# A change to a kernel

A Trainium2 kernel in raw Bass for eight cores. Each change is traced through the code before it is run; then its result is given, and at the end why.

## The inputs

From the reference program:

~~~python
D_MODEL = 1024
BATCH = 8
SEQ = 2048
DEPTH = 1
DEC_BATCH = 128
DEC_SEQ = 1
PAST_LEN = 16384
PAGE_SIZE = 128
N_META = 16
POOL_WIDTH = D_MODEL // 2
POOL_WINDOWS = (2, 4, 8, 16)
POOL_GROUPS = len(POOL_WINDOWS)
POOL_GROUP = POOL_WIDTH // POOL_GROUPS
POOL_MAXW = max(POOL_WINDOWS)
POOL_BUF = POOL_MAXW - 1
HG_HEADS = 4
HG_WIDTH = D_MODEL // 2
HG_DK = 128
HG_DV = HG_WIDTH // HG_HEADS
HG_KTOT = HG_HEADS * HG_DK
HG_CHUNK = 64
D_FF = 4 * D_MODEL
EPS = 1e-6
SPLITS = (POOL_WIDTH, HG_KTOT, HG_KTOT, HG_WIDTH, HG_WIDTH, D_MODEL, D_MODEL)
N_IN = sum(SPLITS)
kernel_name = 'hybrid_pool_hgrn2_meta_decoder_step'
def setup_inputs(seed: int = 0) -> dict:
    key = jax.random.key(seed)
    ks = jax.random.split(key, 20)
    nrm = jax.random.normal
    f32 = jnp.float32
    return {
        'x_prompt': nrm(ks[0], (BATCH, SEQ, D_MODEL), f32),
        'x_sample': nrm(ks[1], (DEC_BATCH, DEC_SEQ, D_MODEL), f32),
        'state_pool': nrm(ks[2], (DEPTH, DEC_BATCH, POOL_BUF, POOL_WIDTH), f32) * 0.5,
        'state_hgrn': nrm(ks[3], (DEPTH, DEC_BATCH, HG_HEADS, HG_DK, HG_DV), f32) * 0.5,
        'meta_tokens': nrm(ks[4], (N_META, D_MODEL), f32),
        'g_mix': 1.0 + 0.02 * nrm(ks[5], (DEPTH, D_MODEL), f32),
        'w_in': nrm(ks[6], (DEPTH, D_MODEL, N_IN), f32) * D_MODEL ** -0.5,
        'w_pool': nrm(ks[7], (DEPTH, POOL_GROUPS, POOL_GROUP, POOL_GROUP), f32) * POOL_GROUP ** -0.5,
        'pool_scale': 1.0 + 0.02 * nrm(ks[8], (DEPTH, POOL_WIDTH), f32),
        'hgrn_lb_logits': 0.5 * nrm(ks[9], (DEPTH + 1, HG_KTOT), f32),
        'g_onorm': 1.0 + 0.02 * nrm(ks[10], (DEPTH, HG_DV), f32),
        'w_a': nrm(ks[11], (DEPTH, POOL_WIDTH, D_MODEL), f32) * POOL_WIDTH ** -0.5,
        'w_b': nrm(ks[12], (DEPTH, HG_WIDTH, D_MODEL), f32) * HG_WIDTH ** -0.5,
        'w_out': nrm(ks[13], (DEPTH, D_MODEL, D_MODEL), f32) * D_MODEL ** -0.5,
        'g_mlp': 1.0 + 0.02 * nrm(ks[14], (DEPTH, D_MODEL), f32),
        'w_up': nrm(ks[15], (DEPTH, D_MODEL, D_FF), f32) * D_MODEL ** -0.5,
        'w_down': nrm(ks[16], (DEPTH, D_FF, D_MODEL), f32) * D_FF ** -0.5,
        'g_final': 1.0 + 0.02 * nrm(ks[17], (D_MODEL,), f32),
    }
~~~

## The kernel

This version passes the check below. Parts that the changes do not touch are left out, as marked.

~~~python
from contextlib import ExitStack
import numpy as np
import concourse.bass as bass
import concourse.mybir as mybir
from concourse.bass_utils import run_bass_kernel_spmd
F32 = mybir.dt.float32
BF16 = mybir.dt.bfloat16
U32 = mybir.dt.uint32
AF = mybir.ActivationFunctionType
ALU = mybir.AluOpType
AXX = mybir.AxisListType.X
EPS = 1e-6
# ... lines 13 to 20 left out
SEMAPHORES = (
    "f_mm", "v_mm", "u_mm", "q_mm", "og_mm", "ga_mm", "ya_mm", "gb_mm", "yb_mm", "o_mm", "x_tr",
    "kt_tr", "A_mm", "U_mm", "O_mm", "ob_tr", "pool_mm", "row_tr", "fold_mm", "so_mm", "sos_tr",
    "up_mm", "down_mm", "ups_mm", "ups_tr",
    "lbs", "exs", "x_sq", "xn", "sf_", "ln_", "ex_", "uext", "q32", "sog", "sga", "sgb", "ktT", "osq", "obT", "h2c",
    "row", "scast", "sosT", "rt", "foldA", "d_yA", "d_sq1", "d_sq2",
    "const", "xn0", "hT", "hB", "scan", "dlt", "kt", "qt", "v_", "sgate", "pstep", "pooled", "hist", "plc", "us_", "plS", "Ev", "AT", "Tst",
# ... lines 28 to 34 stand in the diff
    t = np.arange(128)[None, :]
    psel = np.zeros((128, 4, 8), np.float32)
# ... lines 37 to 42 left out
class Banks:
# ... lines 44 to 51 left out
    def one(self, unit, sem, value):
        b = self.at % self.n
        self.at += 1
        was, self.freed[b] = self.freed[b], (sem, value)
        self.home[unit] = b
        return b, [was] if was else []
# ... lines 58 to 66 left out
def build_program():
    nc = bass.Bass("TRN2", target_bir_lowering=False, dynamic_dma_scratch_size=4096)
    def din(name, shape):
        return nc.dram_tensor(name, shape, F32, kind="ExternalInput").ap()
    def dout(name, shape):
        return nc.dram_tensor(name, shape, F32, kind="ExternalOutput").ap()
# ... lines 73 to 89 left out
    nhp = dout("nhp", [4, 128, 128])
    nps = dout("nps", [16, 15, 512])
# ... lines 92 to 97 stand in the diff
        ps = es.enter_context(nc.psum_tensor("ps", [128, 8, 512], F32))
        S = {n: es.enter_context(nc.semaphore(n)) for n in SEMAPHORES}
# ... lines 100 to 108 left out
        Swdn = [(Sw["gb1"], 32), (S["wa_in"], 32), (S["wb_in"], 32), (Swdn[0], 16), (Swdn[1], 16), (S["wo_in"], 32)]
        Sxs = es.enter_context(nc.semaphore("xs_in"))
        def view(off, n, dt):
            a = arena[:, off // 2:(off + n * (4 if dt == F32 else 2)) // 2]
            return a.bitcast(F32) if dt == F32 else a
# ... lines 114 to 123 left out
        wb = view(take(8192), 4096, BF16).rearrange("p (c n) -> p c n", c=4)
# ... lines 125 to 146 left out
        st = keep(64, F32)
# ... lines 148 to 182 left out
        sog = view(o_sog, 2048, BF16).rearrange("p (t n) -> p t n", t=4)
        o_pt = take(4224)
# ... lines 185 to 191 stand in the diff
        T2 = [view(o_T2 + 2176 * i, 544, F32) for i in range(2)]
        sgb = T2
        o_T3 = take(4 * 2176)
        T3 = [view(o_T3 + 2176 * i, 544, F32) for i in range(4)]
        t2 = T3[0:2]
        osq = [T3[2 + i][:, 0:512] for i in range(2)]
        sga = [keep(544, BF16) for i in range(2)]
# ... lines 199 to 204 stand in the diff
        q32 = T1
        s0 = [view(o_T1 + 2176 * i, 512, F32).rearrange("p (h n) -> p h n", h=4) for i in range(4)]
# ... lines 207 to 239 left out
        def lane(j):
            return slice(32 * j, 32 * j + 32)
        banks = Banks()
# ... lines 243 to 250 left out
        def ci(g, m):
            return 4 * g + m + 1
        def gi(g, m):
            return 8 * g + m + 1
# ... lines 255 to 264 left out
        def bti(k):
            return k + 1
        def hbi(g, t):
            return 4 * g + t + 1
        def hT_of(g):
            return 1 if g == 3 else 0
# ... lines 271 to 276 stand in the diff
            return 544 if g == 0 else 512
        def d0(g):
# ... lines 279 to 287 left out
        def _(h):
            def xt(g, t):
# ... lines 290 to 293 left out
                src = xnsp if t < 0 else xn[t % 2]
# ... lines 295 to 301 left out
                for k in range(8):
                    i = h.transpose(out=o[:, k, 0:rows], in_=src[0:rows, k * 128:(k + 1) * 128], identity=ident_b[0:rows, 0:rows])
                i.then_inc(S["x_tr"], 1)
            def xt_next(g, t):
                b, free = banks.one(("xt", g, t), S["hT"], xi(g, t))
                for f in free:
# ... lines 308 to 313 left out
            def feature(unit, W, m, g, done, sem, value):
                H = hT[g % 2]
                if g == 0:
                    b, free = banks.two(unit, sem, value)
                else:
                    b, free = banks.one(unit, sem, value)
                for f in free:
# ... lines 321 to 329 left out
            def f_unit(g, m):
                if m == 0:
                    h.wait_ge(S["hT"], xi(g, 3))
                feature(("f", g, m), wf[m // 2], m % 2, g, S["f_mm"], S["sf_"], ci(g, m))
            def f_first():
                h.wait_ge(Sw["f"], 16)
                h.wait_ge(S["hT"], 3)
                for half in range(2):
                    for m in range(4):
                        if half == 0 and m == 1:
                            xt(0, 2)
                        if half == 0 and m == 2:
                            h.wait_ge(S["f2_in"], 16)
# ... lines 343 to 351 left out
            def u_unit(g, m):
                if g == 0 and m == 0:
                    h.wait_ge(Sw["u"], 16)
                feature(("u", g, m), wblk[SLOT["u"]], m, g, S["u_mm"], S["uext"], ci(g, m))
            def q_unit(g, m):
                if g == 0 and m == 0:
                    h.wait_ge(Sw["q"], 16)
                feature(("q", g, m), wblk[SLOT["q"]], m, g, S["q_mm"], S["q32"], ci(g, m))
            def ga_unit(g, m):
                if g == 0 and m % 4 == 0:
                    h.wait_ge(Sw[f"ga{m // 4}"], 16)
                feature(("ga", g, m), wblk[SLOT[f"ga{m // 4}"]], m % 4, g, S["ga_mm"], S["sga"], gi(g, m))
            def gb_unit(g, m):
                if g == 0 and m % 4 == 0:
                    h.wait_ge(Sw[f"gb{m // 4}"], 16)
                feature(("gb", g, m), wblk[SLOT[f"gb{m // 4}"]], m % 4, g, S["gb_mm"], S["sgb"], gi(g, m))
            def tokens(unit, W, g, t, done, sem, value):
                H = hT[g % 2]
                c = 0 if t < 0 else base(g) + 128 * t
                b, free = banks.one(unit, sem, value)
                for f in free:
                    h.wait_ge(*f)
                for k in range(8):
                    if t < 0:
                        for j in range(4):
                            i = h.matmul(ps[lane(j), b, 0:128], lhsT=H[:, k, 0:32], rhs=W[:, k, 128 * j:128 * j + 128], start=(k == 0), stop=(k == 7))
# ... lines 378 to 388 left out
            def ya_unit(g, m):
                b, free = banks.one(("ya", g, m), S["ya"], gi(g, m))
                for f in free:
                    h.wait_ge(*f)
                if m == 0:
                    h.wait_ge(S["pooled"], ci(g, 3))
# ... lines 395 to 400 left out
            def yb_unit(g, m):
                b, free = banks.one(("yb", g, m), S["t2"], gi(g, m))
# ... lines 403 to 413 stand in the diff
                h.wait_ge(S["Tst"], 17)
# ... lines 415 to 418 left out
                i.then_inc(S["ya_mm"], 1)
# ... lines 420 to 429 stand in the diff
                    h.wait_ge(S["mrg"], 33)
# ... lines 431 to 435 left out
            def o_unit(g, t, half):
                rows = 128
                b, free = banks.one(("o", g, t, half), S["oadd"], gi(g, 2 * t + half))
                for f in free:
                    h.wait_ge(*f)
                if g == 0 and t == 0 and half == 0:
                    h.wait_ge(S["wo_in"], 16)
                for k in range(8):
                    if t == 0 and half == 0:
                        h.wait_ge(S["mrg"], gi(g, k))
                    i = h.matmul(ps[0:rows, b, :], lhsT=mT[:, k, 128 * t:128 * t + rows], rhs=wo[:, k, half * 512:(half + 1) * 512], start=(k == 0), stop=(k == 7))
                i.then_inc(S["o_mm"], 1)
            def o_first():
                to = []
                for half in range(2):
                    b, free = banks.one(("o", 3, 0, half), S["oadd"], gi(3, half))
                    to.append(b)
                    for f in free:
                        h.wait_ge(*f)
                for ks in (range(6), range(6, 8)):
                    for half in range(2):
                        for k in ks:
                            if half == 0:
                                h.wait_ge(S["mrg"], gi(3, k))
# ... lines 460 to 473 left out
            def r_a(g, t):
                k = 4 * g + t
                c = 32 + 128 * t
                h.wait_ge(S["kt"], ci(g, 3))
# ... lines 478 to 481 left out
                h.wait_ge(S["qt"], ci(g, 3))
                if k < 2:
                    h.wait_ge(*banks.freed[4 + k])
                if k >= 2:
                    h.wait_ge(S["ob"], obi(k - 2))
# ... lines 487 to 491 left out
            def r_o(g, t):
# ... lines 493 to 505 left out
                if k >= 2:
                    h.wait_ge(S["ob"], obi(k - 2))
# ... lines 508 to 511 left out
                    i = h.matmul(pO(k)[:, n, :], lhsT=qt[:, n, c:c + 128], rhs=Smb[k % 2][:, n, :], start=False, stop=(n == 3))
                i.then_inc(S["O_mm"], 1)
# ... lines 514 to 520 stand in the diff
                for n in range(4):
                    i = h.transpose(out=o[:, n, 0:rows], in_=ob[k % 2][0:rows, n * 128:(n + 1) * 128], identity=ident_b[0:rows, 0:rows])
                i.then_inc(S["ob_tr"], 1)
            def rows_out(src, n):
                b, free = banks.one(("row", n), S["row"], n + 1)
                for f in free:
# ... lines 527 to 531 left out
                for k in range(4):
                    i = h.transpose(out=ps[0:16, b, k * 128:(k + 1) * 128], in_=src[:, k, :], identity=ident_f)
                i.then_inc(S["row_tr"], 1)
            def sample_pool():
                b, free = banks.one("spool", S["plc"], 1)
                for f in free:
                    h.wait_ge(*f)
                h.wait_ge(S["st_in"], 32)
                h.wait_ge(S["pk_in"], 16)
                for gg in range(4):
                    for j in range(2):
                        i = h.matmul(ps[lane(gg), b, j * 128:j * 128 + 128], lhsT=pk[0:120, 256:288], rhs=stp_sb[0:120, j, gg * 128:(gg + 1) * 128], start=True, stop=True)
                i.then_inc(S["pool_mm"], 1)
            def sample_pool_turned():
                b, free = banks.one("spoolT", S["plS"], 4)
                for f in free:
# ... lines 548 to 552 left out
            def fold_wa(gg):
                if gg == 0:
                    h.wait_ge(S["wa_in"], 16)
                    h.wait_ge(S["fold1"], 4)
                for half in range(2):
                    b, free = banks.one(("fold", gg, half), S["foldA" if half else "fold"], gg + 1)
                    for f in free:
                        h.wait_ge(*f)
                    h.matmul(ps[:, b, :], lhsT=wpb[:, gg * 128:(gg + 1) * 128], rhs=wa[:, gg, half * 512:(half + 1) * 512], start=True, stop=True).then_inc(S["fold_mm"], 1)
            def sample_o(b):
                h.wait_ge(S["scast"], b + 1)
                if b % 8 == 0:
                    h.wait_ge(S["ob"], obi(4 * (1 + b // 8) + 3))
# ... lines 566 to 568 left out
            def sample_rows():
                b = 4
                h.wait_ge(S["ob"], obi(14))
# ... lines 572 to 575 left out
            def first_recurrence_and_a():
# ... lines 577 to 590 left out
                rows_out(u_s, 0)
                ga_unit(0, 1)
# ... lines 593 to 599 stand in the diff
                r_o(0, 2)
# ... lines 601 to 607 stand in the diff
                ga_unit(0, 5)
# ... lines 609 to 615 stand in the diff
                ya_unit(0, 6)
                xt_next(1, 1)
            def recurrence_and_a(g):
# ... lines 619 to 626 left out
                r_a(g, 1)
                ga_unit(g, 1)
# ... lines 629 to 642 stand in the diff
                r_o(g, 3)
                ya_unit(g, 4)
# ... lines 645 to 651 stand in the diff
                if g < 3:
                    xt_next(g + 1, 1)
# ... lines 654 to 656 left out
            def b_and_samples(g):
                st = 8 * (g - 1) if g in (1, 2) else None
                gb_unit(g, 0)
                r_p(4 * g + 3)
# ... lines 661 to 668 left out
                if g == 3:
                    r_p(16)
# ... lines 671 to 713 left out
            banks.freed[4:] = [(S["ob"], obi(2)), (S["ob"], obi(3)), (S["Tst"], 5), (S["ktT"], kti(3))]
# ... lines 715 to 743 left out
            def up_unit(g, f):
                W = wblk[f // 4]
                c = (f % 4) * 128
                b, free = banks.one(("up", g, f), S["rt"], un(g, f))
# ... lines 748 to 763 left out
            def up_samples_turned():
                b, free = banks.one("upT", S["aTs"], 1)
# ... lines 766 to 822 left out
        def _(h):
            def x_sq(g, t):
                rows = 32 if t < 0 else 128
                z = 48 if t < 0 else 8 * t
                src = xsp if t < 0 else xr[t]
# ... lines 828 to 834 left out
            def x_n(g, t):
                rows = 32 if t < 0 else 128
                z = 48 if t < 0 else 8 * t
                src = xsp if t < 0 else xr[t]
                h.wait_ge(S["x_rs"], rsi(g, t))
                dst = xnsp if t < 0 else xn[t % 2]
# ... lines 841 to 849 left out
                h.activation(out=dst[0:rows, :], in_=src[0:rows, :], func=AF.Copy, scale=st[0:rows, z + 2:z + 3]).then_inc(S["xn"], 1)
            def f_ev(g, m):
                h.wait_ge(S["f_mm"], ci(g, m))
                if g > 0:
                    h.wait_ge(S["qt"], ci(g - 1, m))
                if g == 1 and m == 0:
                    h.wait_ge(S["row_out"], 16)
# ... lines 857 to 866 left out
            def ln(g, m):
                c = 16 if g == 0 else 32
                h.wait_ge(S["sf_"], ci(g, m))
                if m >= 2:
                    h.wait_ge(S["kt"], ci(g, m - 2))
                elif g > 0:
                    h.wait_ge(S["t2"], gi(g - 1, 7))
# ... lines 874 to 876 left out
            def exps(g, m):
# ... lines 878 to 881 left out
                h.wait_ge(S["dlt"], ci(g, m))
# ... lines 883 to 886 left out
                h.wait_ge(S["exs"], 2 * ci(g, m) - 1)
                h.activation(out=T3[m][:, 32:544], in_=T2[i][:, 32:544], func=AF.Exp).then_inc(S["exs"], 1)
                h.wait_ge(S["exs"], 2 * ci(g, m))
                h.activation(out=T2[i][:, c:544], in_=T2[i][:, c:544], func=AF.Exp, scale=-1.0).then_inc(S["ex_"], 1)
            def v_ev(g, t):
# ... lines 892 to 895 left out
                h.activation(out=v[:, t, :], in_=ps[:, banks.home["v", g, t], :], func=AF.Copy).then_inc(S["v_"], 1)
            def u_ev(g, m):
                h.wait_ge(S["u_mm"], ci(g, m))
                b = banks.home["u", g, m]
                if g == 0:
                    h.activation(out=u_s[:, m, :], in_=ps[:, b, 0:16], func=AF.Copy).then_inc(S["us_"], 1)
                h.activation(out=halves(g, uext[m][:, d0(g):544]), in_=wide(g, b), func=AF.Copy).then_inc(S["uext"], 1)
            def q_ev(g, m):
                h.wait_ge(S["q_mm"], ci(g, m))
                h.wait_ge(S["kt"], ci(g, m))
# ... lines 906 to 909 left out
            def og_ev(g, t):
                h.wait_ge(S["og_mm"], ti(g, t))
                b = banks.home["og", g, t]
                if t < 0:
                    for j in range(4):
                        i = h.activation(out=sog_sp[0:32, 128 * j:128 * j + 128], in_=ps[lane(j), b, 0:128], func=AF.Silu)
                    i.then_inc(S["sog"], 1)
                else:
                    if g > 0:
                        h.wait_ge(S["ob"], obi(4 * (g - 1) + t))
                        h.wait_ge(Shb[2 + t // 2], 64 * g)
                    h.activation(out=sog[:, t, :], in_=ps[:, b, :], func=AF.Silu).then_inc(S["sog"], 1)
            def fold_scale():
                h.wait_ge(S["wp_in"], 16)
                h.wait_ge(S["pk_in"], 16)
                for gg in range(4):
                    h.activation(out=wpb[:, gg * 128:(gg + 1) * 128], in_=wpf[:, gg * 128:(gg + 1) * 128], func=AF.Copy, scale=psc[:, gg:gg + 1]).then_inc(S["fold1"], 1)
            def fold_ev(gg):
                h.wait_ge(S["fold_mm"], 2 * gg + 2)
                h.activation(out=wa[:, gg, 512:1024], in_=ps[:, banks.home["fold", gg, 1], :], func=AF.Copy).then_inc(S["foldA"], 1)
            def ga_ev(g, m):
                h.wait_ge(S["ga_mm"], gi(g, m))
                if m >= 2:
                    h.wait_ge(S["ya"], gi(g, m - 2))
# ... lines 934 to 937 left out
            def gb_ev(g, m):
                h.wait_ge(S["gb_mm"], gi(g, m))
                if m >= 2:
                    h.wait_ge(S["t2"], gi(g, m - 2))
                else:
                    h.wait_ge(S["kt"], ci(g, 3))
# ... lines 944 to 947 left out
            def ktT_ev(k):
# ... lines 949 to 952 left out
                h.activation(out=ktT[k % 2][0:rows], in_=psT[0:rows, 0:4, :], func=AF.Copy).then_inc(S["ktT"], 1)
            def o_sq(k):
                h.wait_ge(S["O_mm"], k + 1)
                if k >= 2:
# ... lines 957 to 968 stand in the diff
                h.wait_ge(S["oadd"], gi(g, 2 * t + 1))
                if t >= 2:
                    h.wait_ge(S["hB"], hbi(g, t - 2))
                elif g < 3:
# ... lines 973 to 976 left out
                h.activation(out=out, in_=src[0:rows, :].rearrange("p (k r j) -> p k r j", k=8, r=4), func=AF.Copy).then_inc(S["h2c"], 1)
            def row_ev(n):
# ... lines 979 to 983 left out
                h.activation(out=row[0:16, :], in_=ps[0:16, banks.home["row", n], :], func=AF.Copy).then_inc(S["row"], 1)
            def sample_cast(b):
# ... lines 986 to 990 left out
                h.activation(out=scast[b % 2], in_=s0[b % 4].rearrange("p h n -> p (h n)"), func=AF.Copy).then_inc(S["scast"], 1)
            def sample_osT(i):
                h.wait_ge(S["so_mm"], 8 * (i + 1))
                src = ps[:, 5, 0:64].rearrange("p (h t) -> p h t", h=4)
                h.activation(out=osT[:, :, 8 * i:8 * i + 8], in_=src[:, :, 8 * i:8 * i + 8], func=AF.Copy).then_inc(S["sosT"], 1)
# ... lines 996 to 999 left out
            def first_recurrence_and_a():
# ... lines 1001 to 1014 left out
                row_ev(0)
# ... lines 1016 to 1028 stand in the diff
                o_sq(3)
# ... lines 1030 to 1036 stand in the diff
                x_n(1, 2)
            def recurrence_and_a(g):
# ... lines 1039 to 1051 left out
                ga_ev(g, 1)
                o_sq(k + 1)
# ... lines 1054 to 1060 stand in the diff
                ga_ev(g, 3)
                o_sq(k + 2)
# ... lines 1063 to 1069 stand in the diff
                ga_ev(g, 5)
                o_sq(k + 3)
# ... lines 1072 to 1078 stand in the diff
                if g == 3:
                    row_ev(1)
                    sample_sq()
            def b_and_samples(g):
                st = 8 * (g - 1) if g in (1, 2) else None
                gb_ev(g, 0)
                obT_ev(4 * g + 3)
# ... lines 1086 to 1095 left out
                if g == 3:
                    obT_ev(16)
# ... lines 1098 to 1110 left out
            h.dma_start(out=pk, in_=pack).then_inc(S["pk_in"], 16)
            h.dma_start(out=xsp[0:16, :], in_=xs).then_inc(S["sp_in"], 16)
            h.dma_start(out=xsp[16:32, :], in_=meta).then_inc(S["sp_in"], 16)
# ... lines 1114 to 1180 left out
            def relu(g, f):
                n = un(g, f)
                h.wait_ge(S["up_mm"], 32 * g + f + 1)
                if n == 1:
                    h.wait_ge(S["row_out"], 32)
# ... lines 1186 to 1241 left out
        def _(h):
# ... lines 1243 to 1249 left out
            def hT_ev(g, t):
# ... lines 1251 to 1253 left out
                h.tensor_tensor(out=hT[g % 2][:, :, c:c + rows], in0=o[:, :, 0:rows], in1=gmix.unsqueeze(2).to_broadcast([128, 8, rows]), op=ALU.mult).then_inc(S["hT"], 1)
            def h2_turn(g, t):
                rows = 128 if t < 4 else 32
                h.wait_ge(S["h2c"], ci(g, t))
                if g < 3 and t == 0:
                    h.wait_ge(S["O_mm"], 4 * g + 4)
                if g < 3 and t == 2:
                    h.wait_ge(S["ob"], obi(4 * g + 3))
# ... lines 1262 to 1275 left out
            def v_ev(g, t):
                h.wait_ge(S["v_mm"], ti(g, t))
                b = banks.home["v", g, t]
                if t < 0:
                    for j in range(4):
                        i = h.tensor_copy(out=v_sp[0:32, 128 * j:128 * j + 128], in_=ps[lane(j), b, 0:128])
# ... lines 1282 to 1284 left out
            def sample_f(m):
                h.wait_ge(S["sf_"], m + 1)
                h.tensor_scalar(out=sk[:, m, :], in0=T1[m][:, 0:16], scalar1=oml[:, m:m + 1], scalar2=None, op0=ALU.mult).then_inc(S["sgate"], 1)
                h.wait_ge(S["sgate"], 2 * m + 1)
                h.tensor_scalar(out=sf[:, m, :], in0=sk[:, m, :], scalar1=-1.0, scalar2=1.0, op0=ALU.mult, op1=ALU.add).then_inc(S["sgate"], 1)
            def scan(g, m):
                c = 16 if g == 0 else 32
                h.wait_ge(S["ln_"], ci(g, m))
                if g > 0 and m < 2:
                    h.wait_ge(S["mrg"], gi(g - 1, 7))
                h.tensor_tensor_scan(out=T3[m][:, c:544], data0=smask[:, c - 16:528], data1=T2[m % 2][:, c:544], initial=0.0, op0=ALU.mult, op1=ALU.add).then_inc(S["scan"], 1)
            def delta(g, m):
# ... lines 1297 to 1299 left out
                h.wait_ge(S["scan"], ci(g, m))
# ... lines 1301 to 1303 left out
            def k_(g, m):
                c = 16 if g == 0 else 32
                h.wait_ge(S["ex_"], ci(g, m))
# ... lines 1307 to 1310 left out
                h.scalar_tensor_tensor(out=kt[:, m, c:544], in0=T1[m][:, c:544], scalar=oml[:, m:m + 1], in1=T2[m % 2][:, c:544], op0=ALU.mult, op1=ALU.mult).then_inc(S["kt"], 1)
            def q_(g, m):
                h.wait_ge(S["q32"], ci(g, m))
                h.wait_ge(S["ex_"], ci(g, m))
# ... lines 1315 to 1318 left out
                h.tensor_tensor(out=qt[:, m, 32:544], in0=q32[m][:, 32:544], in1=T3[m][:, 32:544], op=ALU.mult).then_inc(S["qt"], 1)
            def decay(g):
                h.wait_ge(S["ex_"], ci(g, 3))
# ... lines 1322 to 1324 left out
                h.tensor_tensor(out=E, in0=D1, in1=D2[:, :, 0:4], op=ALU.mult).then_inc(S["Ev"], 1)
# ... lines 1326 to 1328 left out
            def pool_end(g, m):
                u, w = uext[m], WINDOWS[m]
                h.wait_ge(S["padd"], ci(g, m))
                h.scalar_tensor_tensor(out=poolT[:, m, 0:512], in0=ptmp[PEND[m]][:, 16:528], scalar=1.0 / w, in1=u[:, 32:544], op0=ALU.mult, op1=ALU.subtract).then_inc(S["pooled"], 1)
# ... lines 1333 to 1336 left out
            def smb(k):
# ... lines 1338 to 1341 left out
                h.tensor_tensor(out=Smb[k % 2], in0=T, in1=E[:, :, k % 4:k % 4 + 1].to_broadcast([128, 4, 128]), op=ALU.mult).then_inc(S["Smb"], 1)
# ... lines 1343 to 1356 left out
                h.tensor_reduce(out=st[0:rows, z:z + 4], in_=osq[k % 2][0:rows, :].rearrange("p (h n) -> p h n", h=4), axis=AXX, op=ALU.add).then_inc(S["red"], 1)
            def norm2(k):
# ... lines 1359 to 1374 stand in the diff
                if m == 0:
                    h.wait_ge(S["hist"], ci(g, 3))
                h.tensor_tensor(out=mT[:, m, 0:512], in0=ps[:, banks.home["ya", g, m], :], in1=sga[m % 2][:, base(g):base(g) + 512], op=ALU.mult).then_inc(S["ya"], 1)
            def yb_ev(g, m):
                h.wait_ge(S["yb_mm"], gi(g, m))
# ... lines 1380 to 1385 stand in the diff
                src = ps[:, 6, 0:128].rearrange("p (m t) -> p m t", m=8)
                h.tensor_tensor(out=mT[:, :, 512:528], in0=src, in1=ga_s, op=ALU.mult).then_inc(S["yas"], 1)
            def yb_samples():
                h.wait_ge(S["yb_mm"], 33)
                h.wait_ge(S["mrg"], 32)
                src = ps[:, 7, 0:128].rearrange("p (m t) -> p m t", m=8)
                h.tensor_tensor(out=t2[0][:, 0:128].rearrange("p (m t) -> p m t", m=8), in0=src, in1=gb_s, op=ALU.mult).then_inc(S["ybs"], 1)
# ... lines 1393 to 1404 left out
            def o_add(g, t, half):
                rows = 128
                dst = xr[t]
                h.wait_ge(S["o_mm"], gi(g, 2 * t + half))
# ... lines 1409 to 1411 left out
                x = dst[0:rows, half * 512:(half + 1) * 512]
                h.tensor_tensor(out=x, in0=ps[0:rows, b, :], in1=x, op=ALU.add).then_inc(S["oadd"], 1)
            def sample_kv(b):
                vb = vrow[b % 8 // 4][:, 512 * (b % 4):512 * (b % 4) + 512]
                h.wait_ge(S["vs_in"], 32 * (b // 8 + 1))
                h.wait_ge(S["sfm"], b + 1)
                for n in range(4):
                    i = h.scalar_tensor_tensor(out=s0[b % 4][:, n, :], in0=vb[:, n * 128:(n + 1) * 128], scalar=sk[:, n, b:b + 1], in1=s0[b % 4][:, n, :], op0=ALU.mult, op1=ALU.add)
# ... lines 1420 to 1423 left out
            def sample_pool():
# ... lines 1425 to 1427 left out
                for gg, w in enumerate(WINDOWS):
                    u2, o2 = (a[:, gg, :].rearrange("p (j t) -> p j t", j=2) for a in (u_s, pool_s))
                    h.scalar_tensor_tensor(out=o2, in0=u2, scalar=1.0 / w - 1.0, in1=sums[:, :, 40 * gg:40 * gg + 8], op0=ALU.mult, op1=ALU.add).then_inc(S["plS"], 1)
# ... lines 1431 to 1433 left out
            def recurrence_and_a(g):
# ... lines 1435 to 1446 left out
                norm1(k)
# ... lines 1448 to 1453 stand in the diff
                A_ev(k + 2)
                ya_ev(g, 1)
# ... lines 1456 to 1461 stand in the diff
                A_ev(k + 3)
# ... lines 1463 to 1465 left out
                    sample_pool()
# ... lines 1467 to 1472 stand in the diff
                ya_ev(g, 5)
# ... lines 1474 to 1479 left out
                if g == 3:
                    h.wait_ge(S["Tst"], 17)
                    h.wait_ge(S["Sm"], 16)
                    h.tensor_tensor(out=Sm, in0=T, in1=D2[:, :, 4:5].to_broadcast([128, 4, 128]), op=ALU.mult).then_inc(S["fin"], 1)
                    norm1(16)
                    norm2(16)
            def b_and_samples(g):
                st = 8 * (g - 1) if g in (1, 2) else None
                if g == 0:
                    h.wait_ge(S["wb_in"], 16)
                    h.tensor_scalar(out=wb, in0=wb, scalar1=gon[:, 0:1], scalar2=None, op0=ALU.mult).then_inc(S["foldb"], 1)
# ... lines 1491 to 1521 left out
            h.wait_ge(S["pk_in"], 16)
# ... lines 1523 to 1526 left out
            h.scalar_tensor_tensor(out=xn[1], in0=xr[1], scalar=1.0 / 1024.0, in1=xr[1], op0=ALU.mult, op1=ALU.mult, accum_out=st[:, 8:9]).then_inc(S["x_sqd"], 1)
# ... lines 1528 to 1535 left out
            h.tensor_scalar(out=oml, in0=lb, scalar1=-1.0, scalar2=1.0, op0=ALU.mult, op1=ALU.add)
# ... lines 1537 to 1690 left out
        def _(h):
# ... lines 1692 to 1712 left out
                h.tensor_tensor(out=mT[:, m, 0:512], in0=mT[:, m, 0:512], in1=t2[m % 2][:, 0:512], op=ALU.add).then_inc(S["mrg"], 1)
# ... lines 1714 to 1742 left out
            def pool_sums(g, m):
# ... lines 1744 to 1749 left out
                src, off, k, j = u, 0, 1, PSTART[m]
                while k < w:
# ... lines 1752 to 1761 left out
                    src, off, k, j = ptmp[j], 16, 2 * k, j ^ 1
# ... lines 1763 to 1766 left out
            def sample_fm(b):
                h.wait_ge(Ssl[b % 4], 16 * (b // 4 + 1))
                h.wait_ge(S["sgate"], 8)
                h.tensor_tensor(out=s0[b % 4], in0=s0[b % 4], in1=sf[:, :, b:b + 1].to_broadcast([128, 4, 128]), op=ALU.mult).then_inc(S["sfm"], 1)
# ... lines 1771 to 1862 left out
            h.tensor_tensor(out=mT[:, :, 512:528], in0=mT[:, :, 512:528], in1=t2[0][:, 0:128].rearrange("p (m t) -> p m t", m=8), op=ALU.add).then_inc(S["mrg"], 1)
# ... lines 1864 to 1867 left out
            h.wait_ge(S["yb_mm"], 33)
            load_wdn(2)
# ... lines 1870 to 1876 stand in the diff
            h.wait_ge(S["o_mm"], 34)
            load_wdn(5)
# ... lines 1879 to 1895 left out
        def _(h):
            def x_rows(g, t):
                return xp[(4 * g + t) * 128:(4 * g + t + 1) * 128, :]
            def load_n(g, t):
# ... lines 1900 to 1908 left out
                elif g > 1:
                    h.wait_ge(Sx1[t], 16 * (g - 1))
                    h.wait_ge(S["h2c"], ci(g - 2, t))
                h.dma_start(out=xr[t], in_=x_rows(g, t)).then_inc(Sx[t], 16)
            def load_r(g, t):
                if g < 3:
                    h.wait_ge(S["xn"], xni(g + 1, t))
                else:
                    h.wait_ge(Sx1[t], 48)
                    h.wait_ge(S["h2c"], ci(2, t))
                h.dma_start(out=xr[t], in_=x_rows(g, t)).then_inc(Sx[t], 16)
            def store_x1(g, t):
                h.wait_ge(S["oadd"], gi(g, 2 * t + 1))
# ... lines 1922 to 1926 left out
            def store_h2(g, t):
                h.wait_ge(S["hB"], hbi(g, t))
                src = hblk3[t] if g == 3 else hblk[t]
# ... lines 1930 to 1935 stand in the diff
            def load_vs(g):
                h.wait_ge(S["O_mm"], 4 * g + 4)
                if g == 1:
                    h.wait_ge(S["vs_out"], 16)
                for i in range(2):
                    r0 = 8 * (g - 1) + 4 * i
                    h.dma_start(out=vrow[i], in_=vsd[r0:r0 + 4, :].rearrange("(o b) n -> o (b n)", o=1).to_broadcast([128, 2048])).then_inc(S["vs_in"], 16)
            def load_s0(b):
                if b % 8 == 0:
                    h.wait_ge(S["qt"], ci(1 + b // 8, 3))
                    if b == 0:
                        h.wait_ge(S["row_out"], 16)
# ... lines 1948 to 1954 left out
            def load_h2(g):
# ... lines 1956 to 1959 left out
                elif g < 3:
# ... lines 1961 to 1963 left out
            def load_d(g, t):
# ... lines 1965 to 1970 left out
                if g == 0:
                    h.wait_ge(Sx1[t], 64)
                    h.wait_ge(S["h2c"], ci(3, t))
# ... lines 1974 to 1976 left out
            def store_y(g, t):
                r0 = (4 * g + t) * 128
                h.wait_ge(S["d_y"], dn(g, t) + 1)
                if t == 4:
                    h.dma_start(out=y_s, in_=xsd[0:16, :]).then_inc(S["nps_out"], 16)
# ... lines 1982 to 1986 left out
            h.dma_start(out=wpf, in_=w_poolT).then_inc(S["wp_in"], 16)
            h.wait_ge(Sw["ga0"], 16)
            for j in range(2):
                h.dma_start(out=stp_sb[0:120, j, :], in_=stp[j * 120:(j + 1) * 120, :]).then_inc(S["st_in"], 16)
            for t in range(4):
                load_n(1, t)
# ... lines 1993 to 2000 stand in the diff
                store_h2(g - 1, 0)
# ... lines 2002 to 2011 left out
                if g < 3:
                    load_n(g + 1, 2)
                    load_n(g + 1, 3)
                    st = 8 * (g - 1)
# ... lines 2016 to 2024 stand in the diff
                    load_s0(st + 4)
# ... lines 2026 to 2032 left out
                else:
# ... lines 2034 to 2039 stand in the diff
                    h.dma_start(out=npp, in_=row[1:16, :]).then_inc(S["row_out"], 16)
                    h.wait_ge(S["nhp_out"], 16)
# ... lines 2042 to 2050 left out
            h.dma_start(out=gfin, in_=g_fin.to_broadcast([128, 1024])).then_inc(S["gf_in"], 16)
# ... lines 2052 to 2066 left out
            h.wait_ge(S["row_out"], 32)
            h.wait_ge(S["nps_out"], 32)
            h.wait_ge(S["nhp_out"], 16)
# ... lines 2070 to 2127 left out
~~~

## The check

Each version is built for the chip and then run in the instruction-level simulator with its race detector on. The run must end, and the outputs must be finite and agree with the reference within bounds. A version can fail by a data race, a semaphore race, a deadlock, NaN or inf, wrong values, a read of memory that it has not written, or a refusal by the build. The simulator fills memory that was never written with NaN and refuses most reads of bytes that still belong to an earlier tile. The race detector takes semaphore waits and drains, with what follows from them, as order. Queue order serves between TensorE's matmuls and transposes, except in the row-tile case below; on another engine it does not order a compute instruction's write after an earlier compute instruction's read, whatever the distance. It also counts as data races, when nothing orders them, two engines on one PSUM bank and 32-partition quadrant, reads included; two matmuls from different row tiles of one tiling mode into one bank and quadrant; and two Pool instructions in which different Q7 cores both read or both write the same 16 partitions, the cores being counted from each operand's start partition. A wait on an engine's compute instruction covers its earlier compute instructions. Most reads of SBUF or PSUM bytes last written under another tensor's name are refused, padding included.

## Change 1, to the kernel above

~~~diff
--- before.py
+++ after.py
@@ -28,7 +28,7 @@
     "Smb", "red", "ob", "ya", "t2", "oadd", "x_sqd", "h2g", "fold1", "fold", "foldb", "skv", "fin", "yas", "ybs",
     "aT", "dsum", "d_x", "d_y", "aTs",
     "x_rs", "rstd", "Sm", "mrg", "sfm", "peps", "padd", "gstep", "d_r1", "d_r2",
-    "pk_in", "sp_in", "wp_in", "wa_in", "wb_in", "wo_in", "gf_in", "f2_in", "st_in", "row_out", "nps_out", "nhp_out", "vs_out", "vs_in",
+    "pk_in", "sp_in", "wp_in", "wa_in", "wb_in", "wo_in", "gf_in", "f2_in", "st_in", "row_out", "nps_out", "nhp_out", "vs_out", "vs_in", "obB", "ob_in", "ob_out0", "ob_out1",
 )
 def _consts():
     s = np.arange(128)[:, None]
@@ -92,6 +92,7 @@
     nhs = dout("nhs", [16, 4, 128, 128])
     x1d = nc.dram_tensor("x1d", [2064, 1024], F32, kind="Internal").ap()
     vsd = nc.dram_tensor("vsd", [16, 512], BF16, kind="Internal").ap()
+    obd = nc.dram_tensor("obd", [12, 128, 512], BF16, kind="Internal").ap()
     h2t = nc.dram_tensor("h2t", [128, 65 * 256], BF16, kind="Internal").ap()
     with ExitStack() as es:
         arena = es.enter_context(nc.sbuf_tensor("arena", [128, TOTAL // 2], BF16))
@@ -185,7 +186,8 @@
         poolT = view(o_pt, 4 * 528, BF16).rearrange("p (c n) -> p c n", c=4)
         xsp = view(o_pt, 1024, F32)
         o_obT = take(4 * 1056)
-        obT = view(o_obT, 4 * 528, BF16).rearrange("p (c n) -> p c n", c=4)
+        obT = view(o_obT, 2048, BF16).rearrange("p (a c n) -> p a c n", a=16, c=4)
+        obTs = view(o_obT + 4096, 64, BF16).rearrange("p (c n) -> p c n", c=4)
         PSTART, PEND = (0, 1, 1, 0), (0, 0, 1, 1)
         ptmp = [view(o_obT + 2112 * i, 528, F32) for i in range(2)]
         o_T2 = take(2 * 2176)
@@ -199,6 +201,7 @@
         AT = [keep(512, BF16).rearrange("p (h n) -> p h n", h=4) for i in range(2)]
         o_ob = take(2048)
         ob = [view(o_ob + 1024 * i, 512, BF16) for i in range(2)]
+        oblk = [view(o_T3 + 2176 * i, 512, BF16) for i in range(2)]
         xnsp = view(o_ob, 1024, BF16)
         o_T1 = take(4 * 2176)
         T1 = [view(o_T1 + 2176 * i, 544, F32) for i in range(4)]
@@ -271,6 +274,11 @@
         def xuse(kind, g):
             n = {"N": 2 * g if g else 1, "R": 2 * g + 3 if g < 3 else 8, "D": 9 + g}[kind]
             return 16 * n
+        def pti(k):
+            return k // 4 + 1 if k < 16 else 5
+        def ooi(k):
+            n = 3 * (k // 4) + k % 4
+            return S[f"ob_out{n % 2}"], 64 * (n // 2 + 1)
         def obi(k):
             return k + 1
         def allc(g):
@@ -403,11 +411,12 @@
                 for f in free:
                     h.wait_ge(*f)
                 if m == 0:
-                    h.wait_ge(S["obT"], bti(4 * g + 3))
+                    h.wait_ge(S["ob_in"], 48 * (g + 1))
+                    h.wait_ge(S["obT"], pti(4 * g + 3))
                     if g == 0:
                         h.wait_ge(S["foldb"], 1)
                 for c in range(4):
-                    i = h.matmul(ps[:, b, :], lhsT=wb[:, c, m * 128:(m + 1) * 128], rhs=obT[:, c, 0:512], start=(c == 0), stop=(c == 3))
+                    i = h.matmul(ps[:, b, :], lhsT=wb[:, c, m * 128:(m + 1) * 128], rhs=obT[:, :, c, :], start=(c == 0), stop=(c == 3))
                 i.then_inc(S["yb_mm"], 1)
             def ya_samples():
                 b = 6
@@ -420,10 +429,10 @@
             def yb_samples():
                 b = 7
                 h.wait_ge(S["ktT"], kti(15))
-                h.wait_ge(S["obT"], bti(16))
+                h.wait_ge(S["obT"], pti(16))
                 for m in range(8):
                     for c in range(4):
-                        i = h.matmul(ps[:, b, 16 * m:16 * m + 16], lhsT=wb[:, c, m * 128:(m + 1) * 128], rhs=obT[:, c, 512:528], start=(c == 0), stop=(c == 3))
+                        i = h.matmul(ps[:, b, 16 * m:16 * m + 16], lhsT=wb[:, c, m * 128:(m + 1) * 128], rhs=obTs[:, c, :], start=(c == 0), stop=(c == 3))
                 i.then_inc(S["yb_mm"], 1)
             def o_samples(half):
                 if half == 0:
@@ -514,7 +523,7 @@
             def r_p(k):
                 rows = 128 if k < 16 else 16
                 h.wait_ge(S["ob"], obi(k))
-                b, free = banks.one(("obT", k), S["obT"], bti(k))
+                b, free = banks.one(("obT", k), S["obT"], pti(k))
                 for f in free:
                     h.wait_ge(*f)
                 o = ps[:, b, :].bitcast(BF16).rearrange("p (k n) -> p k n", k=8)
@@ -593,7 +602,6 @@
                 ya_unit(0, 0)
                 r_o(0, 1)
                 ga_unit(0, 2)
-                r_p(0)
                 r_a(0, 2)
                 ya_unit(0, 1)
                 ga_unit(0, 3)
@@ -601,7 +609,6 @@
                 ya_unit(0, 2)
                 sample_pool()
                 ga_unit(0, 4)
-                r_p(1)
                 r_a(0, 3)
                 ya_unit(0, 3)
                 sample_pool_turned()
@@ -609,7 +616,6 @@
                 r_o(0, 3)
                 ya_unit(0, 4)
                 ga_unit(0, 6)
-                r_p(2)
                 ya_unit(0, 5)
                 xt_next(1, 0)
                 ga_unit(0, 7)
@@ -629,14 +635,12 @@
                 ya_unit(g, 0)
                 r_o(g, 1)
                 ga_unit(g, 2)
-                r_p(4 * g)
                 r_a(g, 2)
                 ya_unit(g, 1)
                 ga_unit(g, 3)
                 r_o(g, 2)
                 ya_unit(g, 2)
                 ga_unit(g, 4)
-                r_p(4 * g + 1)
                 r_a(g, 3)
                 ya_unit(g, 3)
                 ga_unit(g, 5)
@@ -645,7 +649,6 @@
                 if g < 3:
                     xt_next(g + 1, 0)
                 ga_unit(g, 6)
-                r_p(4 * g + 2)
                 ya_unit(g, 5)
                 ga_unit(g, 7)
                 ya_unit(g, 6)
@@ -957,12 +960,14 @@
                     h.wait_ge(S["red"], k - 1)
                 h.activation(out=osq[k % 2], in_=ps[:, 4 + k % 2, :], func=AF.Square, scale=128.0 ** -0.5).then_inc(S["osq"], 1)
             def obT_ev(k):
-                rows, c = (128, 128 * (k % 4)) if k < 16 else (16, 512)
-                h.wait_ge(S["ob_tr"], bti(k))
-                if k < 16 and k % 4 == 0:
+                h.wait_ge(S["ob_tr"], pti(k))
+                if k < 16:
                     h.wait_ge(S["pooled"], ci(k // 4, 3))
                 o = ps[:, banks.home["obT", k], :].bitcast(BF16).rearrange("p (k n) -> p k n", k=8)
-                h.activation(out=obT[:, :, c:c + rows], in_=o[:, 0:4, 0:rows], func=AF.Copy).then_inc(S["obT"], 1)
+                if k < 16:
+                    h.activation(out=obT[:, 12:16].rearrange("p a c n -> p c a n"), in_=o[:, 0:4, :].rearrange("p c (a n) -> p c a n", a=4), func=AF.Copy).then_inc(S["obT"], 1)
+                else:
+                    h.activation(out=obTs, in_=o[:, 0:4, 0:16], func=AF.Copy).then_inc(S["obT"], 1)
             def h2c(g, t):
                 rows = 128 if t < 4 else 16
                 src = xr[t] if t < 4 else xsr
@@ -1016,13 +1021,11 @@
                 ga_ev(0, 1)
                 o_sq(1)
                 ga_ev(0, 2)
-                obT_ev(0)
                 ktT_ev(2)
                 ga_ev(0, 3)
                 o_sq(2)
                 x_sq(1, 0)
                 ga_ev(0, 4)
-                obT_ev(1)
                 ktT_ev(3)
                 x_sq(1, 1)
                 ga_ev(0, 5)
@@ -1030,7 +1033,6 @@
                 x_n(1, 0)
                 x_sq(1, 2)
                 ga_ev(0, 6)
-                obT_ev(2)
                 x_n(1, 1)
                 x_sq(1, 3)
                 ga_ev(0, 7)
@@ -1054,7 +1056,6 @@
                 if nxt:
                     x_n(g + 1, 0)
                 ga_ev(g, 2)
-                obT_ev(k)
                 ktT_ev(k + 2)
                 if nxt:
                     x_sq(g + 1, 1)
@@ -1063,7 +1064,6 @@
                 if nxt:
                     x_n(g + 1, 1)
                 ga_ev(g, 4)
-                obT_ev(k + 1)
                 ktT_ev(k + 3)
                 if nxt:
                     x_sq(g + 1, 2)
@@ -1072,7 +1072,6 @@
                 if g in (1, 2):
                     x_n(g + 1, 2)
                 ga_ev(g, 6)
-                obT_ev(k + 2)
                 if nxt:
                     x_sq(g + 1, 3)
                 ga_ev(g, 7)
@@ -1359,16 +1358,31 @@
                 rows, z = (128, 32 + 8 * (k % 2)) if k < 16 else (16, 48)
                 g, t = k // 4, k % 4
                 h.wait_ge(S["rstd"], k + 1)
-                if k >= 2:
-                    h.wait_ge(S["ob_tr"], bti(k - 2))
+                if k >= 2 and t == 1:
+                    h.wait_ge(S["ob_tr"], pti(k - 2))
+                elif k >= 2:
+                    h.wait_ge(S["obB"], 3 * ((k - 2) // 4) + (k - 2) % 4 + 1)
                 if k < 16:
                     h.wait_ge(S["sog"], ti(g, t))
                     src, gate = ps[:, 4 + k % 2, :], sog[:, t, :]
                 else:
                     src, gate = ps[0:16, 4, :], sog_sp[0:16, :]
                 for n in range(4):
-                    i = h.scalar_tensor_tensor(out=ob[k % 2][0:rows, n * 128:(n + 1) * 128], in0=src[:, n * 128:(n + 1) * 128], scalar=st[0:rows, z + 4 + n:z + 5 + n], in1=gate[:, n * 128:(n + 1) * 128], op0=ALU.mult, op1=ALU.mult)
+                    x, y = src[:, n * 128:(n + 1) * 128], gate[:, n * 128:(n + 1) * 128]
+                    out = ob[k % 2][0:rows, n * 128:(n + 1) * 128]
+                    if k < 16 and t < 3:
+                        x, y = x.rearrange("p (j r) -> p j r", j=4), y.rearrange("p (j r) -> p j r", j=4)
+                        out = ob[k % 2].rearrange("p (j c r) -> p j c r", j=4, c=4)[:, :, n, :]
+                    i = h.scalar_tensor_tensor(out=out, in0=x, scalar=st[0:rows, z + 4 + n:z + 5 + n], in1=y, op0=ALU.mult, op1=ALU.mult)
                 i.then_inc(S["ob"], 1)
+            def ob_turn(k):
+                g, t = k // 4, k % 4
+                h.wait_ge(S["ob"], obi(k))
+                if t == 0 and g > 0:
+                    h.wait_ge(S["mrg"], gi(g - 1, 7))
+                if t == 2:
+                    h.wait_ge(*ooi(k - 2))
+                h.transpose(out=oblk[t % 2], in_=ob[k % 2]).then_inc(S["obB"], 1)
             def ya_ev(g, m):
                 h.wait_ge(S["ya_mm"], gi(g, m))
                 h.wait_ge(S["sga"], gi(g, m))
@@ -1380,6 +1394,10 @@
                 h.wait_ge(S["sgb"], gi(g, m))
                 if m >= 2:
                     h.wait_ge(S["mrg"], gi(g, m - 2))
+                else:
+                    h.wait_ge(*ooi(4 * g + m))
+                    if m == 0:
+                        h.wait_ge(*ooi(4 * g + 2))
                 h.tensor_tensor(out=t2[m % 2][:, 0:512], in0=ps[:, banks.home["yb", g, m], :], in1=sgb[m % 2][:, base(g):base(g) + 512], op=ALU.mult).then_inc(S["t2"], 1)
             def ya_samples():
                 h.wait_ge(S["ya_mm"], 33)
@@ -1448,6 +1466,7 @@
                 A_ev(k + 1)
                 norm2(k)
                 ya_ev(g, 0)
+                ob_turn(k)
                 T_(k + 1)
                 smb(k + 2)
                 norm1(k + 1)
@@ -1456,6 +1475,7 @@
                 norm2(k + 1)
                 T_(k + 2)
                 ya_ev(g, 2)
+                ob_turn(k + 1)
                 smb(k + 3)
                 if g == 0:
                     pool_copy()
@@ -1467,6 +1487,7 @@
                 norm2(k + 2)
                 T_(k + 3)
                 ya_ev(g, 4)
+                ob_turn(k + 2)
                 if g in (1, 2):
                     hT_ev(g + 1, 0)
                 norm1(k + 3)
@@ -1870,7 +1891,7 @@
             h.wait_ge(S["mrg"], 33)
             h.wait_ge(S["osq"], 17)
             h.wait_ge(S["red"], 17)
-            h.wait_ge(S["ob_tr"], bti(16))
+            h.wait_ge(S["ob_tr"], pti(16))
             h.wait_ge(S["row_out"], 32)
             load_wdn(3)
             load_wdn(4)
@@ -1930,6 +1951,18 @@
                 dst = h2t.rearrange("(r j) (b n) -> b j r n", r=4, n=256)
                 for a in range(1 if t == 4 else 4):
                     h.dma_start(out=dst[16 * g + 4 * t + a], in_=src[lane(a), :].rearrange("p (r n) -> p r n", r=4)).then_inc(Shb[t % 4], 16)
+            def store_ob(k):
+                n = 3 * (k // 4) + k % 4
+                h.wait_ge(S["obB"], n + 1)
+                dst = obd[n].rearrange("(j r) (i n) -> i r j n", j=4, i=4)
+                for i in range(4):
+                    h.dma_start(out=dst[i], in_=oblk[k % 4 % 2][lane(i), :].rearrange("p (j n) -> p j n", j=4)).then_inc(S[f"ob_out{n % 2}"], 16)
+            def load_ob(k):
+                n = 3 * (k // 4) + k % 4
+                h.wait_ge(*ooi(k))
+                if k % 4 == 0:
+                    h.wait_ge(S["pooled"], ci(k // 4, 3))
+                h.dma_start(out=obT[:, 4 * (k % 4):4 * (k % 4) + 4].rearrange("p a c n -> p (a c n)"), in_=obd[n]).then_inc(S["ob_in"], 16)
             def store_vs():
                 h.wait_ge(S["v_"], 5)
                 h.dma_start(out=vsd, in_=v_sp[0:16, :]).then_inc(S["vs_out"], 16)
@@ -1993,8 +2026,16 @@
             h.wait_ge(S["row"], 1)
             h.dma_start(out=nps[:, 14, :], in_=row[0:16, :]).then_inc(S["row_out"], 16)
             store_vs()
-            for t in range(4):
-                load_r(0, t)
+            store_ob(0)
+            store_ob(1)
+            load_ob(0)
+            load_r(0, 0)
+            store_ob(2)
+            load_ob(1)
+            load_r(0, 1)
+            load_ob(2)
+            load_r(0, 2)
+            load_r(0, 3)
             h.dma_start(out=nps[:, 0:14, :], in_=stp.rearrange("(b r) c -> b r c", r=15)[:, 1:15, :]).then_inc(S["nps_out"], 16)
             for g in range(1, 4):
                 store_x1(g - 1, 0)
@@ -2016,9 +2057,15 @@
                     for i in range(4):
                         load_s0(st + i)
                     load_r(g, 0)
+                    store_ob(4 * g)
                     load_r(g, 1)
+                    store_ob(4 * g + 1)
+                    load_ob(4 * g)
                     load_vs(g)
                     load_r(g, 2)
+                    store_ob(4 * g + 2)
+                    load_ob(4 * g + 1)
+                    load_ob(4 * g + 2)
                     load_r(g, 3)
                     store_s0(st)
                     store_s0(st + 1)
@@ -2034,6 +2081,12 @@
                     load_h2(0)
                     for t in range(4):
                         load_r(3, t)
+                    store_ob(12)
+                    store_ob(13)
+                    load_ob(12)
+                    store_ob(14)
+                    load_ob(13)
+                    load_ob(14)
                     h.wait_ge(S["fin"], 1)
                     h.dma_start(out=nhp.rearrange("a k v -> k a v"), in_=Sm).then_inc(S["nhp_out"], 16)
                     h.wait_ge(S["row"], 2)
~~~

### Trace

1. The diff, in order.
- Names: `obB`, `ob_in`, `ob_out0`, `ob_out1`; DRAM `obd` [12,128,512] bf16.
- `obT` becomes [128,16,4,32] at `o_obT`; `obTs` takes the 128 bytes at +4096; `oblk[0..1]` lie over `T3[0..1]`.
- Helpers `pti(k)` and `ooi(k)`.
- PE: `yb_unit` waits `ob_in` and `pti`, with a 3-D rhs; `yb_samples` reads `obTs`; `r_p` is kept only for k = 3, 7, 11, 15, 16.
- ACT: `obT_ev` likewise, writing `obT[:, 12:16]` or `obTs`.
- DVE: `norm2` permutes columns for t < 3 and waits `obB`; new `ob_turn`; `yb_ev` waits `ooi`.
- Pool: `pti(16)` before `load_wdn(3)`.
- SP: `store_ob`, `load_ob`, interleaved with `load_r`.

2. Sizes. `obT` holds 16*4*32 = 2048 bf16 = 4096 bytes, `obTs` 64 bf16 = 128 bytes; together 4224 = 4*1056, exactly the `take`. `oblk[i]` uses 1024 of the 2176 bytes of `T3[i]`. No SBUF growth.

3. Is the permuted layout right? `norm2` writes head n, feature 32j+r to column 128j+32n+r. The Trainium skill (VectorE) says that the DVE transposes 32x32 blocks separately. So `oblk[32i+r, 128j+32c+n]` = token 32i+n, head c, feature 32j+r. `store_ob` sends partition group i to rows 32j+r, columns 128i + (c n). `load_ob` puts row 32j+r on that partition and columns as (a c n), with a = 4t+i. Thus `obT[f, a, c, n]` is head c, feature f, token 32a+n, and `rhs=obT[:, :, c, :]` walks 512 tokens in order, matching `wb[:, c]`. The PE path for t = 3 uses unpermuted columns, and `obT_ev` splits 128 tokens into a = 12..15. Values agree. Row 16 takes the unpermuted branch, and `obTs[:, c, :]` receives it.

4. Operands. Each store source is [32,4,128] against `dst[i]` [32,4,128]; each load is [128,512] both sides. Partitions step only in dim 0 on SBUF. The transpose is bf16 SBUF to SBUF. `norm2` has [128,4,32] on out, in0 and in1, with one PSUM tensor input. The matmul rhs is [128,16,32] into a 512-column output: the count is right, and the inner runs are dense. How the builder compares a 3-D rhs with a 2-D output is not in the printed lines; a small residual risk.

5. Counts of `ob_tr` and `obT`. r_p(3), (7), (11), (15), (16) give 1..5; pti gives 1, 2, 3, 4, 5. `norm2(5)` waits ob_tr 1, `norm2(9)` 2, `norm2(13)` 3. `yb_unit(3,0)` waits obT 4, `yb_samples` 5, Pool ob_tr 5. No surviving printed wait uses `bti`.

6. Counts of `obB`. The DVE issues ob_turn(4g), (4g+1), (4g+2): 3g+1, 3g+2, 3g+3. `norm2(2)` waits 1, and ob_turn(0) precedes it; `norm2(3)` waits 2, after ob_turn(1). `norm2(4)` waits 3, `norm2(16)` waits 12. Every one is incremented earlier on the same queue, so no self-deadlock, and each guards the same `ob` slot against the transpose's read.

7. Can stores mix on one `ob_out` semaphore? Store n uses sem n%2, four DMAs of 16, target 64*(n//2+1). n = 0 reaches 64 on sem 0; n = 2 starts only after ob_turn(2), which waits `ooi(0)`. n = 3 shares sem 1 with n = 1: ob_turn(4) waits `mrg` gi(0,7), which follows yb_ev(0,1)'s `ooi(1)`. n = 4 shares sem 0 with n = 2: yb_ev(0,0) waits `ooi(2)`. The last, n = 11, targets sem 1 = 384 = 6*64. No two stores on one semaphore are in flight together. `ob_in` waits 48, 96, 144, 192, always all three loads, and the next group's loads follow `mrg`.

8. Is `oblk` safe on `T3`? `q_` reads `T3[0..1]` on DVE, and DVE queue order does not serve. `ob_turn` waits `ob` obi(k), a later DVE instruction, so earlier reads are covered. The ACT exp writes are before `ex_`, awaited by `q_`. `t2` of the previous group is read by Pool up to `mrg` gi(g-1,7), awaited. Slot 0's reuse at t = 2 waits `ooi(k-2)`. `yb_ev` overwrites both only after `ooi(4g)`, `ooi(4g+2)` and, at m = 1, `ooi(4g+1)`. The next scan waits `mrg`. Closed.

9. Is `obT` free when loaded? It lies over `ptmp`. load_ob(4g) waits `pooled` ci(g,3), after pool_end's last read; later loads follow it on SP. `obT_ev(4g+3)` has its own `pooled` wait, and `obTs` follows obT_ev(15). The reuse of `ptmp` after yb reads lies in left-out lines of `pool_sums`; `yb_unit` cannot run before the loads landed. The `obd` read waits for its writes' full count.

10. Removed ACT waits. `obT_ev(4g)` gave ACT `pooled` before `u_ev(g+1)` overwrote `uext`, and `u_ev` prints no such wait. `obT_ev(4g+3)` now holds it, in b_and_samples(g), before the next group's u. `ktT_ev(k+2)` waits are partly left out; its `kt_tr` name suggests a wait on PE after the earlier reads, but that is unseen.

11. Deadlock, group 0. SP: store_ob(0) needs obB 1, store_ob(1) obB 2, load_ob(0) needs pooled 4, already met since ya_unit(0,0) waits for it. load_r(0,0) needs x_n(1,0) from ACT, which waits on nothing from later stores. ob_turn(2) needs only store_ob(0). Closed.

12. Groups 1 and 2. load_vs waits O_mm 4g+4 before store_ob(4g+2). r_o(g,3) needs norm2(4g+1), smb(4g+3) and A_ev(4g+3), all ahead of ob_turn(4g+2) on DVE, and that transpose needs only store_ob(4g), ahead on SP. load_r(g,2) needs x_n(g+1,2), behind ga_ev(g,5) and so ya_ev(g,3), also ahead. Closed.

13. Group 3. `load_h2(0)` and the four load_r(3,t) stand before store_ob(12), while ob_turn(14) holds the DVE until that store. load_r(3,t) waits group 2's h2c and Sx1, finished: og_ev(3) already needs `Shb` 192. `load_h2(0)`'s waits are left out; the printed lines show no cycle.

14. PSUM rotation. Three fewer `banks.one` calls per group shift later units, but `home` and `freed` move with them. Units reach further back in the old order, so waits get easier. Lines that switch between four and eight banks are left out.

15. Reuse by `load_wdn`. ob_tr 5 follows norm2(16), hence ob_turn(14); `mrg` 33 follows yb_ev and so all ob stores. Covered.

16. Weighing. No printed line gives a fault. The riskiest new access is the transpose into `oblk` over `T3`/`t2`, closed by `h.wait_ge(S["mrg"], gi(g - 1, 7))`, the `ob` wait and `ooi`. Residual doubts are unseen waits (load_h2, bank switching) and the 3-D rhs. A pass is the forecast.

Verdict before the run: it passes the check (chance of passing: 77 in 100).

### Result

The version passed the check. It also gave the right result on a Trainium2 chip.

## Why change 1 passed

A near version failed with a semaphore race:

~~~text
SemaphoreRace: SP (I-9480) waits for semaphore $213 ob_out >= 64, which can be met by SP (I-9471) (incremented it to 16), SP (I-9472) (incremented it to 32), SP (I-9473) (incremented it to 48), SP (I-9474) (incremented it to 64) and also by SP (I-9476) (incremented it to 80), SP (I-9477) (incremented it to 96), SP (I-9478) (incremented it to 112), SP (I-9479) (incremented it to 128): on hardware the wait may pass after either.
~~~

From that version to this one:

~~~diff
--- before.py
+++ after.py
@@ -29,5 +29,5 @@
     "aT", "dsum", "d_x", "d_y", "aTs",
     "x_rs", "rstd", "Sm", "mrg", "sfm", "peps", "padd", "gstep", "d_r1", "d_r2",
-    "pk_in", "sp_in", "wp_in", "wa_in", "wb_in", "wo_in", "gf_in", "f2_in", "st_in", "row_out", "nps_out", "nhp_out", "vs_out", "vs_in", "obB", "ob_out", "ob_in",
+    "pk_in", "sp_in", "wp_in", "wa_in", "wb_in", "wo_in", "gf_in", "f2_in", "st_in", "row_out", "nps_out", "nhp_out", "vs_out", "vs_in", "obB", "ob_in", "ob_out0", "ob_out1",
 )
 def _consts():
@@ -278,5 +278,6 @@
             return k // 4 + 1 if k < 16 else 5
         def ooi(k):
-            return 64 * (3 * (k // 4) + k % 4 + 1)
+            n = 3 * (k // 4) + k % 4
+            return S[f"ob_out{n % 2}"], 64 * (n // 2 + 1)
         def obi(k):
             return k + 1
@@ -1381,5 +1382,5 @@
                     h.wait_ge(S["mrg"], gi(g - 1, 7))
                 if t == 2:
-                    h.wait_ge(S["ob_out"], ooi(k - 2))
+                    h.wait_ge(*ooi(k - 2))
                 h.transpose(out=oblk[t % 2], in_=ob[k % 2]).then_inc(S["obB"], 1)
             def ya_ev(g, m):
@@ -1395,5 +1396,7 @@
                     h.wait_ge(S["mrg"], gi(g, m - 2))
                 else:
-                    h.wait_ge(S["ob_out"], ooi(4 * g + 2))
+                    h.wait_ge(*ooi(4 * g + m))
+                    if m == 0:
+                        h.wait_ge(*ooi(4 * g + 2))
                 h.tensor_tensor(out=t2[m % 2][:, 0:512], in0=ps[:, banks.home["yb", g, m], :], in1=sgb[m % 2][:, base(g):base(g) + 512], op=ALU.mult).then_inc(S["t2"], 1)
             def ya_samples():
@@ -1954,8 +1957,8 @@
                 dst = obd[n].rearrange("(j r) (i n) -> i r j n", j=4, i=4)
                 for i in range(4):
-                    h.dma_start(out=dst[i], in_=oblk[k % 4 % 2][lane(i), :].rearrange("p (j n) -> p j n", j=4)).then_inc(S["ob_out"], 16)
+                    h.dma_start(out=dst[i], in_=oblk[k % 4 % 2][lane(i), :].rearrange("p (j n) -> p j n", j=4)).then_inc(S[f"ob_out{n % 2}"], 16)
             def load_ob(k):
                 n = 3 * (k // 4) + k % 4
-                h.wait_ge(S["ob_out"], ooi(k))
+                h.wait_ge(*ooi(k))
                 if k % 4 == 0:
                     h.wait_ge(S["pooled"], ci(k // 4, 3))
~~~

The likeliest break was the completion count of the `obd` stores. SP issues `store_ob(0)` and `store_ob(1)`, four DMAs each, before `load_ob(0)` waits.

In the near version all eight raised `ob_out`. The message shows the wait for 64 reachable by the first four (16 to 64) or by the next four (80 to 128). By the order on SP these are likely store 0, store 1 and the wait of `load_ob(0)`. The Trainium skill's DMA page states the rule: with two DMAs in flight on one semaphore, the count can be filled by the wrong one.

Here `then_inc(S[f"ob_out{n % 2}"], 16)` gives neighbouring stores different semaphores, and `ooi` returns the matching one with `64 * (n // 2 + 1)`. Store n = 2 returns to `ob_out0` only after `load_ob(0)` waited for 64 on SP; `ob_turn(2)` waits for it too. For n = 3, 4 and 5 the values are 128 on `ob_out1`, 192 on `ob_out0` and 192 on `ob_out1`; SP waits for the previous store on that semaphore before each. The last, n = 11, is 384 on `ob_out1`. In `yb_ev`, m = 0 waits for stores 4g and 4g+2 and m = 1 for 4g+1, which covers both overlaid `t2` slots.

The trace in hindsight. The forecast was right. Step 7 decided it: it follows each parity semaphore and shows that a store starts only after the previous one on it was waited for. The waits of `load_ob` on SP give the same order more directly. Step 16 ranks the `T3` overlay first, though the near run broke on the semaphore of step 7. Steps 9, 10, 13 and 14 lean on left-out lines (the Pool sums, `ktT_ev`, `load_h2`, the bank switch), and "waits get easier" in step 14 is a guess. The pass settles, in the simulator, that these places hold in this program; the chip run shows a right result, and with it that the 3-D matmul operand of step 4 is accepted.

To carry over. When a change adds DMA stores whose completion is waited for one at a time, list which are in flight together and check that no two of them raise the same semaphore; alternating two semaphores is enough only if each store is ordered after the completion of the one two before it, or after the wait for it.
